# A change to a kernel

A Trainium2 kernel in Tile. Each change is traced through the code before it is run; then its result is given, and at the end why.

## The inputs

From the reference program:

~~~python
D_MODEL = 1024
BATCH = 1
SEQ = 256
DEPTH = 2
N_MIXERS = 2
N_Q_HEADS = 8
N_KV_HEADS = 2
HEAD_DIM = D_MODEL // N_Q_HEADS
Q_PER_KV = N_Q_HEADS // N_KV_HEADS
ROT_DIM = HEAD_DIM // 4
ROPE_THETA = 500000.0
WINDOW = 128
BLOCK = 128
D_RNN = 3 * D_MODEL // 2
N_RNN_BLOCKS = 16
RNN_BLOCK_W = D_RNN // N_RNN_BLOCKS
CONV_W = 4
CONV_LEFT = 2
LRU_C = 8.0
D_FF = 4 * D_MODEL
DN_ALPHA = (2.0 * DEPTH) ** 0.25
DN_BETA = (8.0 * DEPTH) ** -0.25
LN_EPS = 1e-5
ADA_INIT = 0.5
N_ATTN_LAYERS = (DEPTH + N_MIXERS - 1) // N_MIXERS
N_RNN_LAYERS = DEPTH // N_MIXERS
DEPTH_2 = 1
GRID_W = 64
CTX_LEN = 256
D_HY = D_MODEL // 4
D_HG = D_MODEL // 2
D_FN = D_MODEL // 4
D_MIX = D_HY + D_HG + D_FN
HY_ORDER = 2
HY_SHORT_CONV = 3
HY_BANDS = 16
HY_EMB_DIM = 1 + 2 * HY_BANDS
HY_FILTER_HIDDEN = 64
HY_DECAY_TARGET = 1e-2
HY_FAST_DECAY_PCT = 0.3
HY_SLOW_DECAY_PCT = 1.5
D_HY_PROJ = (HY_ORDER + 1) * D_HY
HG_HEAD_DIM = 128
HG_HEADS = D_HG // HG_HEAD_DIM
HG_CHUNK = 64
FN_GROUPS = 4
def setup_inputs(seed=0):
    out = dict(first_inputs(seed))
    for name, value in second_inputs(seed + 1).items():
        if name != "x":
            out[name + "_2"] = value
    return out
def setup_inputs(seed=0):
    import zlib
    import numpy as np
    out = dict(_drawn_inputs(seed))
    spreads = {}
    factors = {'attn_sinks': 8.0,
     'rnn_conv_b': 3.234,
     'rnn_b_a': 31.35,
     'rnn_b_x': 27.615,
     'ctx_2': 25.58,
     'c_ctx_2': 8.0,
     'hy_conv_b_2': 4.297,
     'hy_filt_b1_2': 2.976,
     'hy_filt_b2_2': 2.761,
     'hy_bias_2': 2.977,
     'hg_norm_g_2': 2.816,
     'fn_b_2': 8.0,
     'fn_norm_g_2': 2.697,
     'hy_filt_freq_2': 2.799,
     'hy_norm_g_2': 4.267}
    for name, (base, spread) in spreads.items():
        noise = np.random.default_rng([zlib.crc32(name.encode()), seed]).standard_normal(out[name].shape)
        drawn = base * np.exp(spread * noise) if base else spread * noise
        out[name] = __import__('jax').numpy.asarray(drawn.astype(out[name].dtype))
    for name, factor in factors.items():
        out[name] = (out[name] * factor).astype(out[name].dtype)
    return out
~~~

## The kernel

This version passes the check below. Parts that the changes do not touch are left out, as marked.

~~~python
import math
from functools import partial
from contextlib import ExitStack
import numpy as np
import concourse.bass as bass
import concourse.tile as tile
from concourse import mybir
from concourse._compat import with_exitstack
F32 = mybir.dt.float32
F32R = mybir.dt.float32r
I32 = mybir.dt.int32
AF = mybir.ActivationFunctionType
OP = mybir.AluOpType
AX = mybir.AxisListType
PSUM = bass.MemoryType.PSUM
D = 1024
S = 256
NH, NKV, HD = 8, 2, 128
ALPHA = float(4.0 ** 0.25)
D_FF = 4096
# ... lines 21 to 29 stand in the diff
    c = {}
    p = np.arange(128)
    small = {}
    small["ident"] = np.eye(128, dtype=f)
    tri = (p[:, None] < p[None, :]).astype(f)
# ... lines 35 to 41 stand in the diff
    pos = np.arange(S, dtype=f)
    inv = (f(500000.0) ** (-np.arange(0, 32, 2, dtype=f) / f(32.0))).astype(f)
    ang = (pos[:, None] * inv[None, :]).astype(f)
    small["cos"] = np.cos(ang).astype(f).reshape(2, 128, 16).transpose(1, 0, 2).reshape(128, 32)
    small["sin"] = np.sin(ang).astype(f).reshape(2, 128, 16).transpose(1, 0, 2).reshape(128, 32)
    q = np.arange(S)
    m = np.where(np.abs(q[:, None] - q[None, :]) <= 128, 0.0, -1e30).astype(f)
# ... lines 49 to 53 left out
    small["rk"] = np.broadcast_to(rk.reshape(1, 16), (128, 16))
    off, cols, o = {}, [], 0
    for k, v in small.items():
# ... lines 57 to 102 left out
    dec = np.exp(-tt * np.abs(d)[None, :]).astype(f)
# ... lines 104 to 106 left out
class Block:
    def __init__(self, parts, a, b):
        self.parts, self.n, self.b = parts, a // len(parts), b
    def __call__(self, i):
        o = (i % self.n) * self.b
        return [u[:, o:o + self.b] for u in self.parts[i // self.n]]
class Stream:
    def __init__(self, tc, stage, parts, depth, ahead):
        self.tc, self.nc, self.stage, self.parts = tc, tc.nc, stage, parts
        self.depth, self.ahead = depth, ahead
        self.items, self.t, self.hl = [], {}, {}
        self.loaded = self.split = self.pos = 0
        self.hold = []
# ... lines 120 to 137 stand in the diff
            elif len(ap.shape) == 4:
                dst = dst.rearrange("p (a b c) -> p a b c", a=ap.shape[1], b=ap.shape[2])
            self.nc.sync.dma_start(dst, ap)
            self.t[i] = t
            self.loaded += 1
    def split_to(self, n):
        nc = self.nc
        while self.split < min(n, len(self.items)):
            i = self.split
            if self.items[i][2]:
                t = self.t.pop(i)
                parts = []
                with ExitStack() as es:
                    for ins in self.hold:
                        es.enter_context(self.tc.issue_after(ins))
                    self.hold = []
                    size = int(np.prod(self.items[i][1].shape[1:]))
# ... lines 155 to 161 left out
                        h = self.parts.tile([128, 1024], F32R, name="wh")[:, :w]
                        l = self.parts.tile([128, 1024], F32R, name="wl")[:, :w]
# ... lines 164 to 192 left out
    def next(self, tag, ahead=None):
        while True:
            got = self.step(ahead)
            if got is not None:
                assert got[0] == tag, (got[0], tag)
                return got[1]
    def split_ahead(self):
        k = self.pos
        while k < len(self.items) and not self.items[k][2]:
            k += 1
        self.load_to(k + 1)
        self.split_to(k + 1)
# ... lines 205 to 208 left out
def tile_model(ctx: ExitStack, tc: tile.TileContext, A, out):
    nc = tc.nc
    PE, V, SC, GP = nc.tensor, nc.vector, nc.scalar, nc.gpsimd
    cst = ctx.enter_context(tc.tile_pool(name="cst", bufs=1))
    stage = ctx.enter_context(tc.tile_pool(name="stage", bufs=NSTAGE))
    parts = ctx.enter_context(tc.tile_pool(name="parts", bufs=NPART))
    res = ctx.enter_context(tc.tile_pool(name="res", bufs=3))
    sml = ctx.enter_context(tc.tile_pool(name="sml", bufs=2))
    W = Stream(tc, stage, parts, NSTAGE, 1)
# ... lines 218 to 220 left out
    x_nat = cst.tile([128, 2, D], F32, name="xnat")
# ... lines 222 to 230 left out
    ident = K("ident")
# ... lines 232 to 251 left out
    for i, (dst, col) in enumerate(((cS, 0), (cS2, 0), (cS2, 1))):
# ... lines 253 to 282 left out
        SC.activation(y, v, AF.Sqrt, bias=epsc[:, eps:eps + 1])
# ... lines 284 to 290 left out
        SC.activation(y, v, AF.Sqrt, bias=epsc[:, eps:eps + 1])
# ... lines 292 to 295 left out
    def mm3(o, a, b, first, last):
        (ah, al), (bh, bl) = a, b
        PE.matmul(o, ah, bh, start=first, stop=False)
        PE.matmul(o, ah, bl, start=False, stop=False)
        return PE.matmul(o, al, bh, start=False, stop=last)
# ... lines 301 to 305 left out
        return psA.tile([128, 512], F32, name="acc")
# ... lines 307 to 318 left out
    def ada_fill(key, cs, wv, c0, n, fin, bank=None, biases=None):
# ... lines 320 to 324 left out
                    st["ps"] = bank() if bank else psC.tile([128, 512], F32, name="adaps")
# ... lines 326 to 334 left out
                        V.tensor_add(R[:, :n], st["ps"][:, :n], biases())
                    else:
                        V.tensor_copy(R[:, :n], st["ps"][:, :n])
# ... lines 338 to 342 left out
    ADP = {}
# ... lines 344 to 349 left out
                    st["acc"] = ADP["pool"].tile([128, 4 * n], F32, name="adav")
# ... lines 351 to 365 left out
        ps = gen()
        pv = ps[:, 0:8 * n].rearrange("p (k s) -> p k s", k=8)
# ... lines 368 to 372 left out
        dst = res.tile([128, D], F32, name="gate")
        nc.sync.dma_start(dst, bass.AP(tensor=ap.tensor, offset=ap.offset, ap=[[0, 128], [1, D]]))
        return dst
    def gate_half(dst, j, acc, add):
        ps = gen()
        sl = slice(512 * j, 512 * j + 512)
        PE.matmul(ps, one.to_broadcast([128, 128]), acc, start=True, stop=True)
        V.scalar_tensor_tensor(dst[:, sl], ps, float(add), dst[:, sl], op0=OP.add, op1=OP.add)
    def gate_sums(acc, add, ap):
        dst = gate_bias(ap)
# ... lines 383 to 386 left out
        ps = gen()
        pv = ps[:, 0:16].rearrange("p (k s) -> p k s", k=8)
# ... lines 389 to 395 left out
        dst = res.tile([128, D], F32, name="gate")
        nc.sync.dma_start(dst, bass.AP(tensor=ap.tensor, offset=ap.offset, ap=[[0, 128], [1, D]]))
# ... lines 398 to 491 left out
        keep, W.items = W.items, []
        for j in jobs:
            j()
        got, W.items = W.items, keep
        return got
    def spread(n_main, emit, fl, end=0):
        done = 0
        for i in range(n_main):
# ... lines 500 to 502 left out
            done = want
# ... lines 504 to 533 left out
    def mlp_items(i, fl, end=4):
# ... lines 535 to 544 left out
    rest = collect([ADA1[1, 1][0], ada2(0)])
# ... lines 546 to 576 left out
    spread(10, lambda k: cols(*order[k], 256), collect([ada2(2)]), 2)
    cols("i", 2304, 512)
    cols("g", 2816, 512)
    tail5 = collect([ada2(3)])
    wo2 = rview("w_out_2", 0)
    for m in (0, 3, 1, 2):
        W.add("out2", wo2[:, 2 * m:2 * m + 2, :])
# ... lines 584 to 608 stand in the diff
    CH = {}
    v1 = cst.tile([108, 128], F32, name="v1")
    v2 = cst.tile([64, 128], F32, name="v2")
    def channel_loads():
        def ch_load(t, base, r, name, ap, n):
            GP.dma_start(t[r:r + n, :], ap)
            CH[name] = (base + r, n)
# ... lines 616 to 630 left out
        ps = gen()
# ... lines 632 to 638 left out
    def turn_split(pool, src, Asc, Bsc, hH, hL, c0, n=4, help=False, rest=None):
        sv = src.rearrange("p (q k) -> p k q", k=8)
        for q in range(2):
            ps = gen()
            pv = ps.rearrange("p (k n) -> p k n", k=4)
            for k in range(4):
                turn = PE.transpose(pv[:, k, :], sv[:, 4 * q + k, :], ident)
            sl = (slice(None), slice(4 * q, 4 * q + 4), slice(c0, c0 + 128))
            v = pool.tile([128, 4, 128], F32, name="tv", bufs=n)
            for k in range(4):
                a, b = Asc[:, 4 * q + k:4 * q + k + 1], Bsc[:, 4 * q + k:4 * q + k + 1]
                if k % 2 or help and q and k:
                    part = V.tensor_scalar(v[:, k, :], pv[:, k, :], a, b, op0=OP.mult, op1=OP.add)
# ... lines 652 to 657 left out
            last = (GP if help else V).tensor_sub(hL[sl], v, hH[sl].bitcast(F32))
        return [last.ins, turn.ins, copy.ins]
    def new_hT():
        return act.tile([128, 8, 256], F32R, name="hH"), act.tile([128, 8, 256], F32R, name="hL")
    ZV = ((1, 1),)
    def residual(pool, yps, G, xo, xn, gain=None, bias=None):
        done = None
        for t in range(2):
# ... lines 666 to 668 left out
            for h in range(2):
                sl = slice(512 * h, 512 * h + 512)
                with ExitStack() as es:
# ... lines 672 to 675 left out
                    done = V.bn_stats(st[:, h, :], r[:, sl])
            V.bn_aggr(mv, st)
            rs = sml.tile([128, 4], F32, name="rstd")
            if gain is not None:
# ... lines 680 to 683 left out
                last = V.scalar_tensor_tensor(xn[:, t, :], r, rs[:, 0:1], bias[:, t], op0=OP.mult, op1=OP.add)
                continue
            with tc.high_priority():
                root_one(rs[:, 0:1], mv[:, 1:2], 0)
                V.scalar_tensor_tensor(rs[:, 2:3], mv[:, 0:1], -1.0, rs[:, 0:1], op0=OP.mult, op1=OP.mult)
                last = V.tensor_scalar(xn[:, t, 0:640], r[:, 0:640], rs[:, 0:1], rs[:, 2:3], op0=OP.mult, op1=OP.add)
                SC.activation(xn[:, t, 640:], r[:, 640:], AF.Identity, bias=rs[:, 2:3], scale=rs[:, 0:1])
        return last.ins
    late = []
    def run_late(ins, n=4):
# ... lines 694 to 703 left out
    def mm_rows(y, hH, hL, w, i, m, first, last):
        wh, wl = w(i)
        for t in range(2):
            ts = slice(128 * t, 128 * t + 128)
# ... lines 708 to 710 left out
    def rms_scale(ms, n, eps, dst):
# ... lines 712 to 714 left out
        newton_rsqrt(dst, t[:, :w])
    def rms_of(src, dst):
# ... lines 717 to 721 left out
            V.bn_stats(st[:, i, :], src[:, i * w:(i + 1) * w])
        V.bn_aggr(mv[:, 0:2], st[:, :n // w])
        with tc.high_priority():
            V.scalar_tensor_tensor(mv[:, 2:3], mv[:, 0:1], mv[:, 0:1], mv[:, 1:2], op0=OP.mult, op1=OP.add)
            rsqrt_col(dst, mv[:, 2:3], 1e-6)
    def bc_row(pool, name, ap, n):
        t = pool.tile([128, n], F32, name=name)
# ... lines 729 to 736 stand in the diff
    Kim = skp.tile([128, 2, 2, 256], F32, name="Kim")
    Sx = sxp.tile([128, 2, 4, 128], F32, name="Sx")
    hps = ExitStack()
    HY = {}
    def hy_filters():
        hp = hps.enter_context(tc.tile_pool(name="hyf", bufs=1, side="right", reuse_waits="tile"))
        z = hp.tile([33, 256], F32, name="hyz")
# ... lines 744 to 811 left out
        ps = gen()
# ... lines 813 to 818 left out
    def attention():
        aes = ExitStack()
        ap = aes.enter_context(tc.tile_pool(name="attn", bufs=1, reuse_waits="tile"))
# ... lines 822 to 827 left out
        hH, hL = new_hT()
        ies = ExitStack()
        ip = ies.enter_context(tc.tile_pool(name="ain", bufs=1, reuse_waits="tile"))
        xT = ip.tile([128, 8, 256], F32, name="xT")
        badd = ip.tile([128, 2, 8], F32, name="badd")
        def turn_in(first):
            for b in (0,) if first else (1, 2, 3):
                pt = accb()
# ... lines 836 to 971 left out
        ps, qa = project(hy)
        ies.close()
        aw = aes.enter_context(tc.tile_pool(name="attw", bufs=2, reuse_waits="tile"))
        ADP["pool"] = aes.enter_context(tc.tile_pool(name="adv", bufs=1, reuse_waits="tile"))
# ... lines 976 to 1011 left out
        ws = [W.next("attn_out")]
# ... lines 1013 to 1045 left out
    lnp = aes_act.enter_context(tc.tile_pool(name="lnp", bufs=1, reuse_waits="tile"))
    W.drain(0)
    def mlp(i, hH, hL, extra=None):
        mes = ExitStack()
        ADP["pool"] = mes.enter_context(tc.tile_pool(name="adv", bufs=1, reuse_waits="tile"))
        mp = mes.enter_context(tc.tile_pool(name="mlp", bufs=2, reuse_waits="tile"))
        y = [[accb(), accb()], [accb(), accb()]]
        hid = {}
        def up(b):
            w = W.next("w1")
            ps = gen()
            pv = ps.rearrange("p (m n) -> p m n", m=2)
            for m in range(2):
                for k in range(8):
                    mm3(pv[:, m, :], [u[:, 128 * m:128 * m + 128] for u in w(k)],
                        (hH[:, k, :], hL[:, k, :]), k == 0, k == 7)
            r = mp.tile([128, 512], F32, name="mr")
            H = mp.tile([128, 2, 256], F32R, name="mH")
            L = mp.tile([128, 2, 256], F32R, name="mL")
            TABLE["after"] = SC.activation(r, ps, AF.Relu)
            ins = V.tensor_mul(r, r, r)
            Hf, Lf = H.rearrange("p m n -> p (m n)"), L.rearrange("p m n -> p (m n)")
            SC.activation(Hf, r, AF.Copy)
            V.tensor_sub(Lf, r, Hf.bitcast(F32))
            hid[b] = (H, L)
            return ins
        def down(bs):
            ws = [W.next("w2", 0 if b == 15 else None) for b in bs]
            order = [(b, t, h) for b in range(len(bs)) for t in range(2) for h in range(2)]
            if len(bs) > 1:
                order = [order[i] for i in (0, 1, 4, 5, 2, 6, 3, 7)]
            done = None
            for i, t, h in order:
                b, w = bs[i], ws[i]
                ts, hs = slice(128 * t, 128 * t + 128), slice(512 * h, 512 * h + 512)
                H, L = hid[b]
                with ExitStack() as es:
                    if done is not None:
                        es.enter_context(tc.issue_after(done))
                    for k in range(2):
                        wh, wl = w(k)
                        last = mm3(y[t][h], (H[:, k, ts], L[:, k, ts]), (wh[:, hs], wl[:, hs]),
                                   b == 0 and k == 0, b == 15 and k == 1)
                if len(bs) > 1:
                    done = last.ins
# ... lines 1091 to 1102 left out
    def post(y, i, j, nxt):
        with tc.tile_pool(name="post", bufs=1, reuse_waits="tile") as pp:
# ... lines 1105 to 1114 left out
        W.hold = ins
        W.holdv, W.nheld = ins, 2
# ... lines 1117 to 1119 left out
    hH, hL = post(y, 0, 0, (0, 1))
# ... lines 1121 to 1154 left out
    for key, c0, c1 in (((0, 0), 0, 128), ((1, 0), 96, 128), ((1, 1), 0, 128), ((0, 1), 0, 64), ((2, 1), 64, 128),
                        ((2, 2), 0, 128), ((1, 2), 0, 32)):
# ... lines 1157 to 1159 left out
    bdp = bds.enter_context(tc.tile_pool(name="bd", bufs=1, reuse_waits="tile"))
# ... lines 1161 to 1186 left out
    hH, hL = post(y, 0, 1, (1, 0))
    def recurrent(hH, hL):
        es = ExitStack()
        rp = es.enter_context(tc.tile_pool(name="rnn", bufs=1, reuse_waits="tile"))
        rw = es.enter_context(tc.tile_pool(name="rnnw", bufs=2, reuse_waits="tile"))
# ... lines 1192 to 1250 left out
            H = rw.tile([128, 3, 256], F32R, name="yH", bufs=1)
            L = rw.tile([128, 3, 256], F32R, name="yL", bufs=1)
# ... lines 1253 to 1296 left out
    hH, hL = post(y, 1, 0, (1, 1))
    bds.close()
    ces = ExitStack()
    cp = ces.enter_context(tc.tile_pool(name="ctx", bufs=1, side="right", reuse_waits="tile"))
# ... lines 1301 to 1307 left out
        SC.activation(dst, dst, AF.Identity, bias=lbt[:, 0, c:c + 1], scale=lbt[:, 1, c:c + 1])
    got = []
    def context_inputs():
        with tc.tile_pool(name="ctxi", bufs=1, side="right", reuse_waits="tile") as pj:
# ... lines 1312 to 1369 left out
    with tc.tile_pool(name="post", bufs=1, reuse_waits="tile") as pp:
# ... lines 1371 to 1379 left out
        return psa_.tile([128, 512], F32, name="acc")
# ... lines 1381 to 1391 left out
    mq = mxs.enter_context(tc.tile_pool(name="mixo", bufs=1, reuse_waits="tile"))
# ... lines 1393 to 1395 left out
    with tc.tile_pool(name="x2p", bufs=2, reuse_waits="tile") as xp:
# ... lines 1397 to 1405 left out
        W.hold = ins
# ... lines 1407 to 1410 left out
    mp_ = mxs.enter_context(tc.tile_pool(name="mixt", bufs=1, reuse_waits="tile"))
# ... lines 1412 to 1416 left out
        ps = gen()
        pv = ps.rearrange("p (m n) -> p m n", m=4)
# ... lines 1419 to 1423 left out
        sl = (slice(None), slice(m0, m0 + n), slice(128 * t, 128 * t + 128))
# ... lines 1425 to 1427 left out
    wp = m5.enter_context(tc.tile_pool(name="mixa", bufs=1, side="right", reuse_waits="tile"))
# ... lines 1429 to 1458 left out
        pt = gen()
# ... lines 1460 to 1463 left out
        Y = wp.tile([128, 2, 2, 256], F32, name="hY")
# ... lines 1465 to 1507 left out
        ps = gen()
# ... lines 1509 to 1587 left out
    wp = m6.enter_context(tc.tile_pool(name="hgrn", bufs=1, side="right", reuse_waits="tile"))
# ... lines 1589 to 1595 left out
        ps = gen()
# ... lines 1597 to 1604 left out
    def out_rows(w, i, m, t, first, last, hh=(0, 1)):
        wh, wl = w(i)
        ts = slice(128 * t, 128 * t + 128)
# ... lines 1608 to 1635 left out
    def hgrn(p):
# ... lines 1637 to 1698 left out
        for t in range(2):
            ps = gen()
            for j in range(2):
                hd = 2 * p + j
                sl = slice(128 * hd, 128 * hd + 128)
                ts = slice(256 * j + 128 * t, 256 * j + 128 * t + 128)
# ... lines 1705 to 1721 left out
            oNs.append(oN)
            yield
        for t in range(2):
            to_mix(wp, oNs[t].rearrange("p h n -> p (h n)"), t, 2 + 2 * p, CV("hgn")[:, 2 * p:2 * p + 2])
            yield
    def after(n, c):
        for _ in range(n):
            yield
        yield from c
    chains += [hgrn(0), after(2, hgrn(1))]
# ... lines 1732 to 1737 stand in the diff
            for m in range(2, 6):
                out_rows(ws[m // 2 - 1], m % 2, m, t, False, m == 5, (h,))
    xsq = sml.tile([128, 2, 2], F32, name="xsq")
    with tc.tile_pool(name="x5p", bufs=2, reuse_waits="tile") as xp:
        for t in range(2):
            for h in range(2):
                sl = slice(512 * h, 512 * h + 512)
                tmp = xp.tile([128, 512], F32, name="xt")
                V.tensor_mul(tmp, y[t][h], MOD["g2"][:, sl])
                V.tensor_add(x_nat[:, t, sl], x_nat[:, t, sl], tmp)
                if t + h < 2:
                    square = SC.activation(tmp, x_nat[:, t, sl], AF.Square, scale=1.0 / 32.0, accum_out=xsq[:, t, h:h + 1])
                    if not t + h:
# ... lines 1751 to 1761 stand in the diff
    sm_ = smr.bitcast(F32)
    nm = xp.tile([128, 24], F32, name="nm")
    n_max = xp.tile([128, 2], I32, name="n_max")
    keyi = xp.tile([128, 2, 14], I32, name="keyi")
    lane = xp.tile([128, 4, 16], F32, name="lane")
    cw0 = xp.tile([128, 2, 2, 2], F32R, name="cw0")
    cw1 = xp.tile([128, 2, 14, 2], F32R, name="cw1")
    plc = xp.tile([128, 4, 14], F32, name="plc")
    Asc, Bsc = ss2[:, 5], ss2[:, 4]
    with tc.tile_pool(name="rtr", bufs=1, reuse_waits="tile") as rp:
# ... lines 1772 to 1782 left out
        rss = []
        lt = {}
        def logits(t, k0, k1):
            ts = slice(128 * t, 128 * t + 128)
# ... lines 1787 to 1792 left out
        for t in range(2):
            sv = x_nat[:, t, :].rearrange("p (q k) -> p k q", k=8)
            for q in range(2):
# ... lines 1796 to 1799 left out
                dst = hv[:, 4 * q:4 * q + 4, 128 * t:128 * t + 128]
                if t and q:
                    V.tensor_copy(dst, pv)
                else:
                    turned = SC.activation(dst, pv, AF.Copy)
            if t == 1:
                SC.activation(sq, x_nat[:, t, 512:], AF.Square, scale=1.0 / 32.0, accum_out=xsq[:, t, 1:2])
# ... lines 1807 to 1813 left out
            rss.append(rs)
        logits(0, 4, 8)
        logits(1, 0, 8)
        for t in range(2):
            lg = gen()
            turned = PE.transpose(lg[:, 0:16], lr[:, 128 * t:128 * t + 128], ident[0:16, 0:16])
            last = V.scalar_tensor_tensor(lv_[:, t, :], lg[:, 0:16], rss[t], lg0, op0=OP.mult, op1=OP.add)
# ... lines 1821 to 1834 stand in the diff
        with tc.issue_after(negated.ins):
            half = low_half(0)
        for t in range(2):
            powers = SC.activation(pr[:, t, :], lv_[:, t, :], AF.Exp, bias=m[:, 1, t:t + 1], accum_out=m[:, 2, t:t + 1])
        with tc.issue_after(powers.ins):
            SC.activation(early, one, AF.Silu)
            SC.activation(tri, K("tri"), AF.Copy)
            SC.activation(ones, one.to_broadcast([128, 128]), AF.Copy)
        with tc.issue_after(half.ins):
# ... lines 1844 to 1848 left out
        def rank(dst, s):
# ... lines 1850 to 1867 left out
        places = rank(er, sv)
# ... lines 1869 to 1884 left out
        V.tensor_scalar(gr, gr, 0.5, None, op0=OP.is_lt)
        V.tensor_scalar(er, er, 1.5, None, op0=OP.is_lt)
        chosen = smr.rearrange("p t (g j) -> p (t g) j", j=4)
        last = V.tensor_tensor(chosen, er, gr.rearrange("p t (g o) -> p (t g) o", o=1).to_broadcast([128, 8, 4]), OP.mult)
# ... lines 1889 to 1911 left out
    def weigh():
        V.tensor_tensor(cmb, pr, sm_, OP.mult)
        V.tensor_reduce(nm[:, 16:18], cmb, axis=AX.X, op=OP.add)
        V.reciprocal(nm[:, 18:20], nm[:, 16:18])
        for t in range(2):
            V.tensor_scalar(cmb[:, t, :], cmb[:, t, :], nm[:, 18 + t:19 + t], None, op0=OP.mult)
        weights(cw0, cmb[:, :, 0:2])
# ... lines 1919 to 1922 left out
    gw = gws.enter_context(tc.tile_pool(name="moew", bufs=2, reuse_waits="tile"))
    def arrange(bank):
        tm = gw.tile([128, 512], F32, name="mhid")[0:16]
        row, more, pick, turned = tm[:, 0:14], tm[:, 16:30], tm[:, 32:46], tm[:, 256:512]
        own_key, above = nm[0:16, 22:23], nm[0:16, 23:24]
        pt = bank()
# ... lines 1929 to 1931 left out
        V.scalar_tensor_tensor(row, nm[0:16, 2:16], 16.0, K("expert")[0:16], op0=OP.mult, op1=OP.add)
        V.scalar_tensor_tensor(own_key, nm[0:16, 21:22], 16.0, K("who")[0:16], op0=OP.mult, op1=OP.add)
        V.tensor_scalar(more, row, own_key, None, op0=OP.is_gt)
        V.tensor_reduce(above, more, axis=AX.X, op=OP.add)
        V.tensor_scalar(pick, K("rank")[0:16], above, None, op0=OP.is_equal)
        yield
        po = bank()
        for t in range(2):
            PE.matmul(po[:, 14 * t:14 * t + 14], turned[:, 128 * t:128 * t + 128], pick, start=True, stop=True)
        key = po[:, 28:42]
        PE.matmul(key, own_key.to_broadcast([16, 128]), pick, start=True, stop=True)
        n, first, end, own = (lane[:, i] for i in range(4))
        V.tensor_copy(keyi[:, 0], key)
        V.tensor_scalar(keyi[:, 1], keyi[:, 0], 15, None, op0=OP.bitwise_and)
        V.tensor_copy(end[:, 2:16], keyi[:, 1])
        V.tensor_sub(end[:, 2:16], key, end[:, 2:16])
# ... lines 1948 to 1959 stand in the diff
        for i in range(14):
            EXPERT[2 + i] = nc.values_load(
                keyi[0:1, 1, i:i + 1], engines=[mybir.EngineType.SP], min_val=0, max_val=15,
                skip_runtime_bounds_check_because="the last four bits of a number")
        yield
        pt = bank()
        for t in range(2):
            PE.transpose(pt[0:16, 128 * t:128 * t + 128], cmb[:, t, :], ident)
        SC.activation(turned, pt[0:16, 0:256], AF.Copy)
        yield
        po = bank()
        for t in range(2):
            PE.matmul(po[:, 14 * t:14 * t + 14], turned[:, 128 * t:128 * t + 128], pick, start=True, stop=True)
        weights(cw1, po[:, 0:28].rearrange("p (t i) -> p t i", t=2))
    def moe_pass(base, W, weigh=None):
        mes = ExitStack()
        pA = mes.enter_context(tc.tile_pool(name="mA", bufs=4, space=PSUM))
        pG = mes.enter_context(tc.tile_pool(name="mG", bufs=2, space=PSUM))
        pM = mes.enter_context(tc.tile_pool(name="mM", bufs=2, space=PSUM))
        acc = [[pA.tile([128, 512], F32, name="macc") for _ in range(2)] for _ in range(2)]
        pos0, pos1 = psm, plc
# ... lines 1981 to 1995 stand in the diff
            _, frm, end, out = (lane[:, i] for i in range(4))
            V.tensor_scalar(out, end, slot, None, op0=OP.is_ge)
            V.scalar_tensor_tensor(out, frm, slot, out, op0=OP.is_lt, op1=OP.mult)
        def gather(g):
# ... lines 2000 to 2111 stand in the diff
            Y[w] = (yH, yL)
        def scatter(w):
            yH, yL = Y.pop(w)
            st = ST.pop(w)
            for h in range(2):
# ... lines 2117 to 2161 stand in the diff
        with tc.issue_after(last.ins):
            V.tensor_mul(fin, x_nat[:, 0, 0:512], fg[:, 0:512])
        mes.close()
    fg = bc_row(xp, "fg", A["final_norm_g_2"], D)
# ... lines 2166 to 2180 stand in the diff
    root_col(rs[:, 2:4], rs[:, 0:2], 1)
    for h in range(2):
        sl = slice(512 * h, 512 * h + 512)
        for t in range(2):
            r = rs[:, 2 + t:3 + t]
            o = x_nat[:, t, sl] if t + h else fin
            if t + h:
                V.scalar_tensor_tensor(o, o, r, fg[:, sl], op0=OP.mult, op1=OP.mult)
            else:
                SC.activation(o, o, AF.Copy, scale=r)
            nc.sync.dma_start(out[0, 128 * t:128 * t + 128, sl], o)
    mo.close()
# ... lines 2193 to 2216 left out
~~~

## The check

Each version is built for the chip and then run in the instruction-level simulator with its race detector on. The run must end, and the outputs must be finite and agree with the reference within bounds. A version can fail by a data race, a semaphore race, a deadlock, NaN or inf, wrong values, a read of memory that it has not written, or a refusal by the build. The simulator fills memory that was never written with NaN and refuses most reads of bytes that still belong to an earlier tile. Tile gives a tile its slot at its first write; tiles of one tag take their slots in the order in which the code first writes them, while other ready work may be reordered; a deadlock over slots is found when the kernel is built.

## Change 1, to the kernel above

~~~diff
--- before.py
+++ after.py
@@ -21,9 +21,10 @@
 D_RNN = 1536
 NE, DE = 16, 512
 CAP = 128
-WINDOWS = [[0], [1], [2, 3], [4, 5], [6, 7, 8], [9, 10, 11], [12, 13], [14, 15]]
-RANK = [0, 13, 1, 12, 2, 10, 11, 3, 8, 9, 4, 7, 5, 6]
-NSTAGE, NPART = 5, 4
+NWIN = 8
+SHARED = (1, 3)
+RANK = [0, 13, 2, 11, 1, 12, 3, 10, 4, 9, 5, 8, 6, 7]
+NSTAGE, NPART, NMORE = 5, 4, 6
 QSCALE = float(HD ** -0.5)
 def _consts():
     f = np.float32
@@ -35,7 +36,7 @@
     small["tri"] = tri
     small["ones"] = np.ones((128, 1), f)
     small["iota"] = np.broadcast_to((p + 4097).astype(f)[None, :], (128, 128))
-    small["slot"] = np.stack([p + 1 + CAP * i for i in range(3)], 1).astype(f)
+    small["slot"] = np.stack([p + 1 + CAP * i for i in range(4)], 1).astype(f)
     small["expert"] = np.broadcast_to(np.arange(2, 16, dtype=f)[None, :], (128, 14))
     small["who"] = np.where((p < 2) | (p > 15), -1e6, p).astype(f)[:, None]
     small["rank"] = np.broadcast_to(np.array(RANK, f)[None, :], (128, 14))
@@ -120,18 +121,39 @@
         self.hold_rest = []
         self.put_off, self.rest = False, None
         self.holdv, self.nheld = [], 0
+        self.keys, self.taken = {}, set()
+        self.more, self.since = None, 0
     def add(self, tag, ap):
         self.items.append((tag, ap, True, None))
     def fill(self, tag, ap, fn):
         self.items.append((tag, ap, False, fn))
+    def add_raw(self, key, ap):
+        self.keys[key] = len(self.items)
+        self.items.append((key, ap, False, None))
+    def extend(self, pool, n):
+        self.more, self.since = (pool, n), self.loaded
+        self.depth += n
+    def take(self, key):
+        i = self.keys[key]
+        self.load_to(self.pos + self.depth)
+        t = self.t.pop(i)
+        self.taken.add(i)
+        while self.pos in self.taken:
+            self.pos += 1
+        return t
     def load_to(self, n):
         while self.loaded < min(n, len(self.items)):
             i = self.loaded
             tag, ap, split, fn = self.items[i]
             if callable(ap):
                 ap = ap()
+                if ap is None:
+                    return
                 self.items[i] = (tag, ap, split, fn)
-            t = self.stage.tile([128, 2048], F32, name="stg")
+            pool = self.stage
+            if self.more and (i - self.since) % self.depth < self.more[1]:
+                pool = self.more[0]
+            t = pool.tile([128, 2048], F32, name="stg")
             dst = t[:, :int(np.prod(ap.shape[1:]))]
             if len(ap.shape) == 3:
                 dst = dst.rearrange("p (a b) -> p a b", a=ap.shape[1])
@@ -584,25 +606,40 @@
     EXPERT = {0: 0, 1: 1}
     def moe_items(add):
         def up(n, i, h):
+            if i not in EXPERT:
+                return None
             e = EXPERT[i]
             v = A[n][0, e] if i < 2 else A[n][0][bass.ds(e, 1)].rearrange("o a n -> (o a) n")
             return v.rearrange("(p k) n -> p k n", k=8)[:, 4 * h:4 * h + 4, :]
         def down(i, h):
+            if i not in EXPERT:
+                return None
             n, e = "moe_w_down_2", EXPERT[i]
             v = A[n][0, e] if i < 2 else A[n][0][bass.ds(e, 1)].rearrange("o a n -> (o a) n")
             return v.rearrange("(m p) n -> p m n", p=128)[:, 2 * h:2 * h + 2, :]
-        for i in range(NE + 1):
-            if i < NE:
-                for n in ("moe_w_gate_2", "moe_w_up_2"):
-                    for h in range(2):
-                        add(n, partial(up, n, i, h))
-            for w in WINDOWS:
-                if w[-1] == i - 1:
-                    for j in w:
-                        for h in range(2):
-                            add("moe_w_down_2", partial(down, j, h))
+        def ups(m):
+            for n in ("moe_w_gate_2", "moe_w_up_2"):
+                for h in range(2):
+                    for i in m:
+                        add((n, i, h), partial(up, n, i, h))
+        def downs(w):
+            m = (2 * w, 2 * w + 1)
+            for i, h in ([(i, h) for i in m for h in range(2)] if w in SHARED else [(i, h) for h in range(2) for i in m]):
+                add(("moe_w_down_2", i, h), partial(down, i, h))
+        late = None
+        for w in range(NWIN):
+            for m in ((2 * w,), (2 * w + 1,)) if w in SHARED else ((2 * w, 2 * w + 1),):
+                ups(m)
+                if late is not None:
+                    downs(late)
+                    late = None
+            if w:
+                late = w
+            else:
+                downs(w)
+        downs(late)
     W.items.extend(tail5)
-    moe_items(W.add)
+    moe_items(W.add_raw)
     aes_act = ExitStack()
     act = aes_act.enter_context(tc.tile_pool(name="act", bufs=1))
     chv = cst.tile([128, 172], F32, name="chv")
@@ -729,8 +766,7 @@
         GP.dma_start(t, bass.AP(tensor=ap.tensor, offset=ap.offset, ap=[[0, 128], [1, n]]))
         return t
     sks = ExitStack()
-    sxs = ExitStack()
-    sxp = sxs.enter_context(tc.tile_pool(name="sx", bufs=1, side="right", reuse_waits="tile"))
+    sxp = ctx.enter_context(tc.tile_pool(name="sx", bufs=1, side="right", reuse_waits="tile"))
     skp = sks.enter_context(tc.tile_pool(name="sk", bufs=1, side="right", reuse_waits="tile"))
     Kre = skp.tile([128, 2, 2, 256], F32, name="Kre")
     Krz = skp.tile([128, 2, 256], F32, name="Krz")
@@ -1732,6 +1768,8 @@
     router_weights()
     weave(values())
     m6.close()
+    more = ctx.enter_context(tc.tile_pool(name="more", bufs=NMORE, side="right", reuse_waits="tile"))
+    W.extend(more, NMORE)
     ws = [W.next("out2"), W.next("out2", 0)]
     for t in range(2):
         for h in range(2):
@@ -1751,11 +1789,10 @@
                         with tc.issue_after(square.ins):
                             SC.activation(xsq[:, 1, 1:2], one, AF.Exp)
     mxs.close()
-    sxs.close()
     mo = ExitStack()
     xp = mo.enter_context(tc.tile_pool(name="moe", bufs=1, reuse_waits="tile"))
-    xrH = xp.tile([128, 2, D], F32R, name="xrH")
-    xrL = xp.tile([128, 2, D], F32R, name="xrL")
+    xrH = xp.tile([128, 2, 8, 128], F32R, name="xrH")
+    xrL = xp.tile([128, 2, 8, 128], F32R, name="xrL")
     rt = xp.tile([128, 4, 2, 16], F32, name="rt")
     pr, se, cmb, psm = (rt[:, i] for i in range(4))
     smr = xp.tile([128, 2, 16], F32R, name="smr")
@@ -1821,14 +1858,15 @@
         with tc.issue_after(turned.ins):
             W.drain(0)
         for t in range(2):
-            turned = SC.activation(xrH[:, t, :], x_nat[:, t, :], AF.Identity, scale=rss[t])
+            turned = SC.activation(xrH[:, t].rearrange("q k p -> q p k"), x_nat[:, t, :].rearrange("q (p k) -> q p k", k=8),
+                                   AF.Identity, scale=rss[t])
         with tc.issue_after(rooted.ins):
-            V.scalar_tensor_tensor(xrL[:, 0, :], x_nat[:, 0, :], rss[0], xrH[:, 0, :].bitcast(F32),
-                                   op0=OP.mult, op1=OP.subtract)
+            V.scalar_tensor_tensor(xrL[:, 0], x_nat[:, 0, :].rearrange("q (p k) -> q k p", k=8), rss[0],
+                                   xrH[:, 0].bitcast(F32), op0=OP.mult, op1=OP.subtract)
         def low_half(h):
-            sl = slice(512 * h, 512 * h + 512)
-            return V.scalar_tensor_tensor(xrL[:, 1, sl], x_nat[:, 1, sl], rss[1], xrH[:, 1, sl].bitcast(F32),
-                                          op0=OP.mult, op1=OP.subtract)
+            sl = slice(4 * h, 4 * h + 4)
+            return V.scalar_tensor_tensor(xrL[:, 1, sl], x_nat[:, 1, :].rearrange("q (p k) -> q k p", k=8)[:, sl], rss[1],
+                                          xrH[:, 1, sl].bitcast(F32), op0=OP.mult, op1=OP.subtract)
         m = rp.tile([128, 4, 2], F32, name="rm")
         V.tensor_reduce(m[:, 0], lv_, axis=AX.X, op=OP.max)
         negated = V.tensor_scalar(m[:, 1], m[:, 0], -1.0, None, op0=OP.mult)
@@ -1948,12 +1986,12 @@
         V.tensor_scalar(n[:, 2:16], end[:, 2:16], 1.0 / 16.0, None, op0=OP.mult)
         V.tensor_copy(n[:, 0:2], nm[:, 0:2])
         V.memset(first, 0.0)
-        V.tensor_copy(first[:, 3:6:2], n[:, 2:5:2])
-        V.tensor_copy(first[:, 13:16:2], n[:, 12:15:2])
-        V.tensor_copy(first[:, 7:11:3], n[:, 6:10:3])
-        V.tensor_add(first[:, 8:12:3], n[:, 6:10:3], n[:, 7:11:3])
+        V.tensor_copy(first[:, 3:8:4], n[:, 2:7:4])
         V.tensor_add(end, first, n)
-        V.tensor_reduce(nm[:, 20:21], end, axis=AX.X, op=OP.max)
+        V.tensor_scalar(own, n, 2.0, None, op0=OP.mult)
+        for w in SHARED:
+            V.tensor_copy(own[:, 2 * w:2 * w + 2], end[:, 2 * w:2 * w + 2])
+        V.tensor_reduce(nm[:, 20:21], own, axis=AX.X, op=OP.max)
         V.tensor_copy(n_max[:, 0:1], nm[:, 20:21])
         for t in range(2):
             V.tensor_add(plc[:, t], po[:, 14 * t:14 * t + 14], first[:, 2:16])
@@ -1981,15 +2019,18 @@
         if base:
             pos0 = gw.tile([128, 2, 16], F32, name="psb", bufs=1)
             pos1 = gw.tile([128, 2, 14], F32, name="plb", bufs=1)
-            V.tensor_scalar(pos0, psm, -float(CAP * base), None, op0=OP.add)
-            V.tensor_scalar(pos1, plc[:, 0:2], -float(CAP * base), None, op0=OP.add)
+            V.tensor_scalar(pos0, psm, -float(CAP // 2 * base), None, op0=OP.add)
+            V.tensor_scalar(pos1, plc[:, 0:2], -float(CAP // 2 * base), None, op0=OP.add)
+            for w in SHARED:
+                sl = slice(2 * w - 2, 2 * w)
+                V.tensor_scalar(pos1[:, :, sl], plc[:, 0:2, sl], -float(CAP * base), None, op0=OP.add)
         iota = K("iota")
         slot = K("slot")[:, base:base + 1]
-        window = {i: w for w, m in enumerate(WINDOWS) for i in m}
-        first = [m[0] for m in WINDOWS]
-        last_of = [m[-1] for m in WINDOWS]
+        units = [u for w in range(NWIN)
+                 for u in ([(w, (2 * w,)), (w, (2 * w + 1,))] if w in SHARED else [(w, (2 * w, 2 * w + 1))])]
         SG, HG, HID, ST, WS, Y = {}, {}, {}, {}, {}, {}
         places = []
+        half = [slice(0, 64), slice(64, 128)]
         def mi():
             return pM.tile([128, 512], F32, name="mmi")
         def own():
@@ -2000,112 +2041,112 @@
             Sg = gw.tile([128, 2, 2, 128], F32R, name="Sg")
             for t in range(2):
                 for j in range(2):
+                    w = 2 * g + j
                     s = Sg[:, t, j, :]
-                    for n, i in enumerate(WINDOWS[2 * g + j]):
+                    for n, i in enumerate((2 * w, 2 * w + 1)):
                         p = pos0[:, t, i:i + 1] if i < 2 else pos1[:, t, i - 2:i - 1]
-                        if n == 0:
+                        if w not in SHARED:
+                            last = V.tensor_scalar(s[:, half[n]], iota[:, half[0]], p, None, op0=OP.is_equal)
+                        elif n == 0:
                             last = V.tensor_scalar(s, iota, p, None, op0=OP.is_equal)
                         else:
                             last = V.scalar_tensor_tensor(s, iota, p, s.bitcast(F32), op0=OP.is_equal, op1=OP.add)
-            if g == 0:
-                W.hold = [last.ins]
-                if weigh:
-                    W.hold = [last.ins, powers.ins]
-                    W.split_ahead()
-                    W.hold = [turned.ins]
-                    with tc.issue_after(last.ins):
-                        places.append(arrange(mi))
-                        next(places[0])
-                        weigh()
-            gH = gw.tile([128, 8, 256], F32R, name="gH")
-            gL = gw.tile([128, 8, 256], F32R, name="gL")
-            done = None
+            if g == 0 and weigh:
+                with tc.issue_after(last.ins):
+                    places.append(arrange(mi))
+                    next(places[0])
+                    weigh()
+            gx = [parts.tile([128, 1024], F32R, name=n).bitcast(F32).rearrange("p (k n) -> p k n", k=4) for n in ("wh", "wl")]
             for q in range(4):
                 ps = mi()
                 pv = ps.rearrange("p (k n) -> p k n", k=2)
-                v = gw.tile([128, 2, 256], F32, name="gv")
                 for k in range(2):
                     kk = 2 * q + k
-                    with ExitStack() as es:
-                        if done is not None:
-                            es.enter_context(tc.issue_after(done.ins))
-                        for t in range(2):
-                            s = Sg[:, t].rearrange("p j n -> p (j n)")
-                            PE.matmul(pv[:, k, :], xrH[:, t, kk::8], s, start=(t == 0), stop=False)
-                            last = PE.matmul(pv[:, k, :], xrL[:, t, kk::8], s, start=False, stop=(t == 1))
-                    done = last if g == 0 else None
+                    for t in range(2):
+                        s = Sg[:, t].rearrange("p j n -> p (j n)")
+                        PE.matmul(pv[:, k, :], xrH[:, t, kk], s, start=(t == 0), stop=False)
+                        PE.matmul(pv[:, k, :], xrL[:, t, kk], s, start=False, stop=(t == 1))
                 for k in range(2):
                     kk = 2 * q + k
-                    SC.activation(v[:, k, :], pv[:, k, :], AF.Identity,
-                                  bias=Bsc[:, kk:kk + 1], scale=Asc[:, kk:kk + 1])
-                SC.activation(gH[:, 2 * q:2 * q + 2, :], v, AF.Copy)
-                V.tensor_sub(gL[:, 2 * q:2 * q + 2, :], v, gH[:, 2 * q:2 * q + 2, :].bitcast(F32))
-            HG[g] = (gH, gL)
+                    dst, a, b = gx[kk // 4][:, kk % 4, :], Asc[:, kk:kk + 1], Bsc[:, kk:kk + 1]
+                    if k:
+                        V.tensor_scalar(dst, pv[:, k, :], a, b, op0=OP.mult, op1=OP.add)
+                    else:
+                        SC.activation(dst, pv[:, k, :], AF.Identity, bias=b, scale=a)
+            HG[g] = gx
             SG[g] = Sg
         def slots(w):
             Sg = SG[w // 2]
-            m = WINDOWS[w]
             pt = mi()
-            pw = pt[:, 256:256 + 2 * len(m)]
+            pw = pt[:, 256:260]
             for t in range(2):
                 PE.transpose(pt[:, 128 * t:128 * t + 128], Sg[:, t, w % 2, :].bitcast(F32), ident)
             for t in range(2):
-                c = cw0[:, t, m[0]:m[-1] + 1] if w < 2 else cw1[:, t, m[0] - 2:m[-1] - 1]
+                c = cw1[:, t, 2 * w - 2:2 * w] if w else cw0[:, t]
                 PE.matmul(pw, Sg[:, t, w % 2, :], c.rearrange("p i a -> p (i a)"), start=(t == 0), stop=(t == 1))
             st = gw.tile([128, 256], F32R, name="mst", bufs=3)
             ws = sml.tile([128, 4], F32, name="mws")
             SC.activation(st, pt[:, 0:256], AF.Copy)
             pv = pw.rearrange("p (i a) -> p i a", a=2)
-            SC.activation(ws[:, 0:len(m)], pv[:, :, 0], AF.Copy)
-            V.tensor_add(ws[:, 0:len(m)], ws[:, 0:len(m)], pv[:, :, 1])
-            if w > 1:
-                V.tensor_tensor(ws[:, 0:len(m)], ws[:, 0:len(m)], lane[:, 3, m[0]:m[-1] + 1], OP.mult)
+            if w in SHARED:
+                SC.activation(ws[:, 0:2], pv[:, :, 0], AF.Copy)
+                V.tensor_add(ws[:, 0:2], ws[:, 0:2], pv[:, :, 1])
+                V.tensor_tensor(ws[:, 0:2], ws[:, 0:2], lane[:, 3, 2 * w:2 * w + 2], OP.mult)
+            else:
+                for n, sl in enumerate(half):
+                    SC.activation(ws[sl, 0:1], pv[sl, n, 0:1], AF.Copy)
+                    V.tensor_add(ws[sl, 0:1], ws[sl, 0:1], pv[sl, n, 1:2])
             ST[w], WS[w] = st, ws
-        def up(i):
-            w = window[i]
-            gH, gL = HG[w // 2]
-            sl = slice(128 * (w % 2), 128 * (w % 2) + 128)
+        def up(u):
+            w, m = units[u]
+            gx = HG[w // 2]
+            o = 128 * (w % 2)
             got = []
             for n in ("moe_w_gate_2", "moe_w_up_2"):
                 if got:
                     yield
                 ps = pG.tile([128, 512], F32, name="mgu")
                 for c in range(2):
-                    u = W.next(n)
+                    ts = [W.take((n, i, c)) for i in m]
                     for k in range(4):
-                        kk = 4 * c + k
-                        mm3(ps, (gH[:, kk, sl], gL[:, kk, sl]), u(k), kk == 0, kk == 7)
+                        kk, first, last = 4 * c + k, c + k == 0, c == 1 and k == 3
+                        for j, t in enumerate(ts):
+                            sl = slice(0, 128) if len(m) == 1 else half[j]
+                            PE.matmul(ps[sl], gx[c][:, k, o + sl.start:o + sl.stop], t[:, 512 * k:512 * k + 512],
+                                      start=first, stop=last)
                 got.append(ps)
             hid = gw.tile([128, 512], F32, name="mhid")
             TABLE["after"] = SC.activation(hid, got[0], AF.Silu)
-            j = i - first[w]
+            j = m[0] % 2
             V.scalar_tensor_tensor(hid, got[1], WS[w][:, j:j + 1], hid, op0=OP.mult, op1=OP.mult)
-            HID[i] = hid
-        def turn(i, ps):
-            hid = HID.pop(i)
+            HID[u] = hid
+        def turn(u, ps):
+            hid = HID.pop(u)
             pv = ps.rearrange("p (m n) -> p m n", m=4)
             for m in range(4):
                 PE.transpose(pv[:, m, :], hid[:, 128 * m:128 * m + 128], ident)
-            hH = gw.tile([128, 4, 128], F32R, name="mhH", bufs=3)
-            hL = gw.tile([128, 4, 128], F32R, name="mhL", bufs=3)
-            SC.activation(hH, pv, AF.Copy)
-            V.tensor_sub(hL, pv, hH.bitcast(F32))
-            HID[i] = (hH, hL)
+            hT = gw.tile([128, 4, 128], F32, name="mhT", bufs=3)
+            SC.activation(hT, pv, AF.Copy)
+            HID[u] = hT
         def down(w, between=None):
             ps = [mi() for _ in range(2)]
-            for i in WINDOWS[w]:
-                if between and i == last_of[w]:
+            mine = [u for u in range(len(units)) if units[u][0] == w]
+            for u in mine:
+                m = units[u][1]
+                if between and u == mine[-1]:
                     between()
-                hH, hL = HID.pop(i)
+                hT = HID.pop(u)
                 for c in range(2):
-                    u = W.next("moe_w_down_2")
-                    end = c == 1 and i == last_of[w]
+                    ts = [W.take(("moe_w_down_2", i, c)) for i in m]
+                    begin, end = u == mine[0] and c == 0, u == mine[-1] and c == 1
                     for a, b in [(0, 0), (0, 1), (1, 0), (1, 1)]:
-                        m, h = (b, a) if end else (a, b)
-                        mm3(ps[h], (hH[:, 2 * c + m, :], hL[:, 2 * c + m, :]), [x[:, 512 * h:512 * h + 512] for x in u(m)],
-                            i == first[w] and c + m == 0, end and m == 1)
-            yH = gw.tile([128, 2, 512], F32R, name="myH")
-            yL = gw.tile([128, 2, 512], F32R, name="myL")
+                        k, h = (b, a) if end else (a, b)
+                        for j, t in enumerate(ts):
+                            sl = slice(0, 128) if len(m) == 1 else half[j]
+                            PE.matmul(ps[h][sl], hT[:, 2 * c + k, sl], t[:, 1024 * k + 512 * h:1024 * k + 512 * h + 512],
+                                      start=begin and k == 0, stop=end and k == 1)
+            yH = parts.tile([128, 1024], F32R, name="wh").rearrange("p (h n) -> p h n", h=2)
+            yL = parts.tile([128, 1024], F32R, name="wl").rearrange("p (h n) -> p h n", h=2)
             for h in range(2):
                 SC.activation(yH[:, h, :], ps[h], AF.Copy)
                 V.tensor_sub(yL[:, h, :], ps[h], yH[:, h, :].bitcast(F32))
@@ -2117,45 +2158,44 @@
                 for t in range(2):
                     s = st[:, 128 * t:128 * t + 128]
                     PE.matmul(acc[t][h], s, yH[:, h, :], start=(w == 0), stop=False)
-                    PE.matmul(acc[t][h], s, yL[:, h, :], start=False, stop=(w == len(WINDOWS) - 1))
+                    PE.matmul(acc[t][h], s, yL[:, h, :], start=False, stop=(w == NWIN - 1))
         gather(0)
-        for i in range(NE):
-            w = window[i]
-            rest = up(i)
-            if i == 0 and weigh:
+        for u, (w, m) in enumerate(units):
+            rest = up(u)
+            if u == 0 and weigh:
                 next(places[0])
                 own()
+                W.load_to(W.pos + W.depth)
             next(rest, None)
-            if i:
-                turn(i - 1, mi())
-            if i == first[w]:
+            if u:
+                turn(u - 1, mi())
+            if m[0] == 2 * w:
                 slots(w)
-            if i == 0 and weigh:
+            if u == 0 and weigh:
                 next(places[0])
-            if i and i + 1 in first and window[i + 1] % 2 == 0:
-                if base and i == 1:
+            if w % 2 and m[-1] == 2 * w + 1 and w + 1 < NWIN:
+                if base and w == 1:
                     own()
-                gather(window[i + 1] // 2)
+                gather((w + 1) // 2)
             next(rest, None)
-            if i == 0 and weigh:
+            if u == 0 and weigh:
                 next(places[0], None)
-            for v in list(Y) if i < NE - 1 else ():
+            for v in list(Y) if u < len(units) - 1 else ():
                 scatter(v)
-            if i and i - 1 == last_of[window[i - 1]]:
-                down(window[i - 1])
-        w = len(WINDOWS) - 1
+            if u and units[u - 1][0] != w:
+                down(units[u - 1][0])
         def between():
-            turn(NE - 1, pG.tile([128, 512], F32, name="mgu"))
+            turn(len(units) - 1, pG.tile([128, 512], F32, name="mgu"))
             for v in list(Y):
                 scatter(v)
-        down(w, between)
-        scatter(w)
+        down(NWIN - 1, between)
+        scatter(NWIN - 1)
         root_next()
-        part = gw.tile([128, 8, 256], F32R, name="gH").bitcast(F32).rearrange("p (a b) n -> p a (b n)", a=4)
+        part = [parts.tile([128, 1024], F32R, name=n).bitcast(F32) for n in ("wh", "wl")]
         for h in range(2):
             sl = slice(512 * h, 512 * h + 512)
             for t in range(2):
-                tmp = part[:, 2 * h + t, :]
+                tmp = part[h][:, 512 * t:512 * t + 512]
                 V.tensor_mul(tmp, acc[t][h], MOD["g5"][:, sl])
                 last = V.tensor_add(x_nat[:, t, sl], x_nat[:, t, sl], tmp)
                 SC.activation(tmp, x_nat[:, t, sl], AF.Square, scale=1.0 / 32.0, accum_out=fsq[:, h, t:t + 1])
@@ -2166,15 +2206,14 @@
     fsq = xp.tile([128, 2, 2], F32, name="fsq")
     fin = xp.tile([128, 512], F32, name="fin")
     moe_pass(0, W, weigh)
-    over = nc.values_load(n_max[0:1, 0:1], min_val=0, max_val=3 * S)
-    with tc.If(over > CAP):
-        W2 = Stream(tc, stage, parts, NSTAGE, 1)
-        moe_items(W2.add)
-        moe_pass(1, W2)
-        with tc.If(over > 2 * CAP):
-            W3 = Stream(tc, stage, parts, NSTAGE, 1)
-            moe_items(W3.add)
-            moe_pass(2, W3)
+    over = nc.values_load(n_max[0:1, 0:1], min_val=0, max_val=2 * S)
+    with ExitStack() as es:
+        for base in range(1, 4):
+            es.enter_context(tc.If(over > CAP * base))
+            again = Stream(tc, stage, parts, NSTAGE, 1)
+            again.extend(more, NMORE)
+            moe_items(again.add_raw)
+            moe_pass(base, again)
     gws.close()
     rs = sml.tile([128, 4], F32, name="rs2")
     V.tensor_add(rs[:, 0:2], fsq[:, 0], fsq[:, 1])
~~~

### Trace

1. The hunks in order.
- Constants: `NWIN = 8`, `SHARED = (1, 3)`, new `RANK`, `NMORE = 6`; `slot` gets 4 columns.
- `Stream`: `add_raw`, `take`, `extend`; `load_to` picks `stage` or `more` (tag `stg`) and stops on `None`.
- `moe_items`: keyed raw items in a new order.
- `sx` stays open to the end; new pool `more`, 6 × [128, 2048] F32.
- `xrH`, `xrL` become [128, 2, 8, 128]; writers rearranged.
- `arrange`: `first`, `own`, `n_max`.
- `moe_pass`: `units`, 64-slot halves, `gx`, `yH`, `yL`, `part` from tags `wh`/`wl`, plain F32 matmuls.
- Tail: three nested `tc.If` passes.

2. Does the layout of `xr` agree? The write view `"q k p -> q p k"` takes feature 8p+k to `xrH[q, t, k, p]`. The read `xrH[:, t, kk]` equals the old `kk::8`. `low_half(0)` covers k 0..3; the call for h = 1 is left out and keeps its signature. Consistent.

3. Are the slot positions right? `first[:, 3:8:4]` is columns 3, 7, copied from `n[:, 2:7:4]`, columns 2, 6: the second members of windows 1 and 3. Other windows keep `first` = 0 and compare with `iota[:, half[0]]`, 64 slots per expert. `own` is 2n for those and `end` for shared ones, so `over > 128*base` means n > 64·base. Offsets agree: `CAP // 2 * base`, and `CAP * base` on `pos1` columns 0:2 and 4:6, which are experts 2, 3 and 6, 7. `max_val=2 * S` = 512 = 4 passes × 128; `slot` has four columns. A shared pair has `end` ≤ 512. `nm[:, 20:21]` is read from `own` before `own()` overwrites `lane[:, 3]`, by program order on one tile.

4. Does item order match take order? Units: u0 (0,(0,1)), u1 (1,(2,)), u2 (1,(3,)), u3 (2,(4,5)), u4 (3,(6,)), u5 (3,(7,)), u6..u9 windows 4..7. Items, relative: ups(0,1) 0-7, downs0 8-11, ups2 12-15, ups3 16-19, ups(4,5) 20-27, downs1 28-31, ups6 32-35, downs2 36-39, ups7 40-43, ups(8,9) 44-51, downs3 52-55, and so on to downs7.
Takes: u0 0-7; u1 12-15, then `down(0)` 8-11; u2 16-19; u3 20-27, `down(1)` 28-31; u4 32-35, `down(2)` 36-39; u5, u6, `down(3)`. Only u1 is out of order: `pos` = 8, `load_to(8 + 11)` reaches item 18 ≥ 15.

5. Is every key loaded when popped? At u0 only items 0-11 exist. `up` is a generator, so `next(places[0])` runs before the first take; it passes the second segment of `arrange`, which fills `EXPERT[2..15]` before its yield. An earlier `load_to` returns at `None` without advancing `loaded`. `take` needs `pos` at the first raw item; `W.drain(0)` does that in lines left out.

6. Can the `stg` slots deadlock? `(i - since) % 11 < 6` gives 6 items per 11 to `more` and 5 to `stage`, so item i goes to the same pool as item i−11. Loads go up to `pos + 10`, and items below `pos` are taken. Subtle case: `ts = [W.take(...) for i in m]` takes two items; the second take sees `pos` advanced by one and loads the item that reuses the first tile's slot, before that tile's matmuls are traced. Allocation is done in scheduling; those matmuls need only the two tiles already ahead on the SP queue, so the wait ends. During u1, slots of 8-11 are held while 12-18 use slots of 1-7, all read by u0. No cycle. At the transition items below `since` all sit in `stage`, and the next six go to the empty `more`; later `stage` items wait on out2 items or ada fills, consumed before the MoE.

7. Do tags `wh`/`wl` (bufs 4) suffice? Per tag in order: gx0, y0 (end u1), gx1 (u2), y1 (u3), y2 (u4), gx2 (u5), y3 (u6), y4 (u7), gx3. gx3 is made in u7 before `down(4)`, so the order is y3, gx3, y4, y5, y6, y7, part. Live at u7: gx2, y3, gx3 = 3; y4 follows `scatter(3)`. At u9: gx3, y5 scattered only in `between`, y6 from `down(6)`: 3. y7 follows. Never above 4.

8. Are PSUM groups sound with halves? In `up`, `ps[0:64]` and `ps[64:128]` each get `start=first`. The Trainium skill, PSUM — Partial Sum Buffer, says a start clears bits only on the quadrants written, so the two groups are independent, and column tiles may share a bank on disjoint partitions. In `down`, `start=begin and k == 0` fires at (0,0) and (0,1), once per bank and half; for shared windows only on the first unit. At the end step k = b, giving stop on k = 1 for both h. In `slots`, `pw` at columns 256:260 starts after both transposes, which keep their data. Same-bank reads by ACT and DVE in `gather` (k = 0 and k = 1 of one `ps`) are on one tile, which Tile serialises.

9. Are weights applied rightly? Non-shared: slots 0-63 take `pv[sl, 0]`, slots 64-127 `pv[sl, 1]`, into `ws[:, 0]`; `j = m[0] % 2` = 0 reads it, all 128 partitions written. Shared: j = 0, 1, masked by `lane[:, 3]`, written by `own()` at u0 in pass 0. For base ≥ 1, `own()` runs at `w % 2 and m[-1] == 2*w + 1` with w = 1: that is u2. But `slots(1)` runs at u1 (`m[0] == 2`), and multiplies by `lane[:, 3, 2:4]`. It therefore reads the previous pass's mask. The old code called `own()` at i = 1, before window 2's `slots`; the new placement is too late for window 1. Stale mask: slot p+1 in (first, end] from the earlier pass rather than p+129. With end of window 1 ≤ 128 the extra pass has no tokens there and the weights are zero, so no harm. With `end` > 128, slots 1..n2 go to expert 2 instead of 3: wrong values.

10. Does that case arise? Tokens give 512 choices over 16 experts, mean 32. Window 1 pairs ranks 0 and 13, the largest and smallest. The sum must exceed 128; routing counts are data and not visible. The final `Square` with `accum_out=fsq` is redone per pass, so an extra pass alone is harmless.

11. Operand legality. `gx` is an F32R tile written and read as F32; `t` and `hT` are F32, so both operands match. Outputs start at partitions 0 and 64. `V.tensor_add(ws[sl], ws[sl], pv[sl])` has one PSUM input. `mws` bufs 2: `WS[w]` is read in its own units only. `Sg` bufs 2 and `mst` bufs 3 hold.

12. Space. `more` adds 48 KiB per partition and `sx` 4 KiB; `gH`, `gL` (2 × 2 × 8 KiB), `gv` (4 KiB) and 6 KiB of `mhH`/`mhL` go, 42 KiB in the MoE phase. `more` opens after `m6` closes, while `mxs` pools live; their sizes are left out, so no total can be formed.

13. Weighing. No race or slot cycle was found. One fault is real, the late `own()` in step 9, but it bites only when window 1 overflows 128 slots, which needs one expert near 128 of 256 tokens; router inputs carry no scale factor pointing that way. The riskiest access otherwise is `stg` reuse under `take`, closed by the `% self.depth` pool choice; space is unverified. Forecast: a pass, with wrong values next and refusal for space after that.

Verdict before the run: it passes the check (chance of passing: 62 in 100).

### Result

The version read memory that it had not written, or went out of bounds.

~~~text
RuntimeError: Attempt to read data for sbuf tensor plc_9138 (id: 1240) accessed memory that's potentially conflicting with
  - L2_7212 (line 1431, id: 967)
~~~

## Trying a fix

The message says that a read of `plc` touched bytes still belonging to `L2`, an earlier tile (line 1431, id 967). `plc` lies in pool `moe`, opened after `mxs.close()`, likely over `L2`'s space. `arrange` writes `plc[:, t]` only in its second segment, which runs at `u == 0`, after `gather(0)`. The change replaced `WINDOWS`, whose windows 0 and 1 were experts 0 and 1, by pairs; so `gather(0)` now builds window 1 from experts 2 and 3 and reads `pos1`, which is `plc` in pass 0, through `enumerate((2 * w, 2 * w + 1))`. A repair must write `plc` between the window 0 and window 1 selections; moving whole windows would undo the pairing. The late `own()` of step 9 is the same slip on `lane[:, 3]` in later passes.

~~~diff
--- before.py
+++ after.py
@@ -2040,6 +2040,12 @@
         def gather(g):
             Sg = gw.tile([128, 2, 2, 128], F32R, name="Sg")
-            for t in range(2):
-                for j in range(2):
+            for j in range(2):
+                if j and g == 0 and weigh:
+                    with tc.issue_after(last.ins):
+                        places.append(arrange(mi))
+                        next(places[0])
+                        weigh()
+                    next(places[0])
+                for t in range(2):
                     w = 2 * g + j
                     s = Sg[:, t, j, :]
@@ -2052,9 +2058,4 @@
                         else:
                             last = V.scalar_tensor_tensor(s, iota, p, s.bitcast(F32), op0=OP.is_equal, op1=OP.add)
-            if g == 0 and weigh:
-                with tc.issue_after(last.ins):
-                    places.append(arrange(mi))
-                    next(places[0])
-                    weigh()
             gx = [parts.tile([128, 1024], F32R, name=n).bitcast(F32).rearrange("p (k n) -> p k n", k=4) for n in ("wh", "wl")]
             for q in range(4):
@@ -2163,6 +2164,5 @@
         for u, (w, m) in enumerate(units):
             rest = up(u)
-            if u == 0 and weigh:
-                next(places[0])
+            if u == 0:
                 own()
                 W.load_to(W.pos + W.depth)
@@ -2175,6 +2175,4 @@
                 next(places[0])
             if w % 2 and m[-1] == 2 * w + 1 and w + 1 < NWIN:
-                if base and w == 1:
-                    own()
                 gather((w + 1) // 2)
             next(rest, None)
~~~

Window 0 needs only `pos0`, so its selections can come first; the first two segments of `arrange` then write all of `plc[:, 0:2]` before window 1 reads it. `EXPERT` is filled before any take, and `own()` precedes `slots(1)` in every pass. The `mmi` order becomes two `arrange` banks, then the gather banks, which two slots should carry. The build had already accepted the space. Wrong values or a race that the stopped run hid remain possible. Chance of passing: 72 in 100.

The patched version passed the check.

The run confirms the new order: `plc` is written before window 1's selections. The patched version was not run on a chip. It cures the fault. Every matmul of `gather(0)` now depends on the first two `arrange` segments, because each reads the selections of both windows. "moving whole windows would undo the pairing" is false: window 1 could be gathered later as a whole, with its pair intact. So is "must": `plc` could also be written before the selections of both windows. No run tested the `own()` hunk alone.

## Why change 1 failed

Tile takes dependencies from the order in which the code is traced. A read traced before the write gets no wait on it and finds whatever the bytes held; the check refuses most reads of bytes that still belong to an earlier tile. The `p` line itself is old: it was safe while `gather(0)` reached only i < 2, the branch that reads `pos0`.

By the code, a chip would compare `iota` with stale bytes and misplace or drop the tokens of window 1 (not run).

The trace in hindsight. No step asked who writes `plc` before `gather(0)` reads it. Step 3 came nearest: "`CAP * base` on `pos1` columns 0:2 and 4:6, which are experts 2, 3 and 6, 7". It checked the offsets and assumed the positions already existed.

Step 5 held the other half: `next(places[0])` at u0 "passes the second segment of `arrange`". It applied that timing to `EXPERT` only. Step 1 hid the shift by not noting that group 0 grew from experts 0, 1 to 0..3.

The counts in steps 4 and 7 hold on recount. Step 12's 42 KiB is short: `myH` and `myL` (2 × 2 × 4 KiB) also leave `gw`, so 58 KiB go. Step 9's late `own()` follows from the code, and the patched version moves it, but no run tested it alone; step 13 was wrong to call it the one real fault. Its "needs one expert near 128" is also too strong: window 1 pairs the largest count with the smallest, so counts of 100 and 29 already overflow 128 slots.

To carry over. When a change regroups loop indices over a line that picks its source by index (`pos0` if `i < 2`, else `pos1`), run the trips, the first above all, with real indices. For each source reached, check that its writer, including one behind a generator's `yield`, is traced earlier.
